# A change to a kernel

A Trainium2 kernel in raw Bass. Each change is traced through the code before it is run; then its result is given, and at the end why.

## The inputs

From the reference program:

~~~python
D_MODEL = 1024
BATCH = 1
SEQ = 1024
DEPTH = 1
DEC_BATCH = 8
DEC_SEQ = 4
PAST_LEN = 512
PAGE_SIZE = 128
MIX_WIDTH = D_MODEL
GDN_WIDTH = MIX_WIDTH // 2
GDN_HEADS = 4
GDN_DK = GDN_WIDTH // GDN_HEADS
GDN_DV = GDN_WIDTH // GDN_HEADS
GDN_CONV = 4
GDN_CHUNK = 64
DIFF_WIDTH = MIX_WIDTH - GDN_WIDTH
DIFF_HEADS = 4
DIFF_DV = DIFF_WIDTH // DIFF_HEADS
DIFF_DQK = DIFF_DV // 2
Q_BLOCK = 128
D_FF = 2816
FFN_CONV = 3
EPS = 1e-6
COL_GDN_Z = 3 * GDN_WIDTH
COL_GDN_B = 4 * GDN_WIDTH
COL_GDN_A = COL_GDN_B + GDN_HEADS
COL_DIFF = COL_GDN_A + GDN_HEADS
IN_COLS = COL_DIFF + 3 * DIFF_WIDTH
kernel_name = 'hybrid_gdn_diffattn_step'
~~~

The reference program's inputs, by name, type and shape:

~~~text
x_prompt: float32 [1, 1024, 1024]
x_sample: float32 [8, 4, 1024]
state_gdn_conv: float32 [1, 8, 3, 1536]
state_gdn_S: float32 [1, 8, 4, 128, 128]
cache_k: float32 [1, 40, 128, 4, 128]
cache_v: float32 [1, 40, 128, 4, 128]
page_table: int32 [8, 4]
state_ffn_conv: float32 [1, 8, 2, 5632]
attn_norm_g: float32 [1, 1024]
w_in: float32 [1, 1024, 3592]
gdn_conv_w: float32 [1, 4, 1536]
gdn_A_log: float32 [1, 4]
gdn_dt_bias: float32 [1, 4]
gdn_out_norm_g: float32 [1, 128]
diff_q_norm_g: float32 [1, 64]
diff_k_norm_g: float32 [1, 64]
diff_lambda_q1: float32 [1, 64]
diff_lambda_k1: float32 [1, 64]
diff_lambda_q2: float32 [1, 64]
diff_lambda_k2: float32 [1, 64]
diff_subln_g: float32 [1, 128]
w_out: float32 [1, 1024, 1024]
ffn_norm_g: float32 [1, 1024]
w_up: float32 [1, 1024, 5632]
ffn_conv_w: float32 [1, 3, 5632]
ffn_conv_b: float32 [1, 5632]
w_down: float32 [1, 2816, 1024]
~~~

## The kernel

This version passes the check below. Parts that the changes do not touch are left out, as marked.

~~~python
import math
from contextlib import ExitStack
import concourse.bass as bass
from concourse import mybir
F32 = mybir.dt.float32
F32R = mybir.dt.float32r
BF16 = mybir.dt.bfloat16
I32 = mybir.dt.int32
ALU = mybir.AluOpType
ACT = mybir.ActivationFunctionType
AX = mybir.AxisListType
P = 128
D = 1024
KT = D // P
SEQ = 1024
NB = 8
NL = 4
NS = NB * NL
T = SEQ + NS
NG = 3
TG = T // NG
H = 4
# ... lines 23 to 61 left out
        at = (self.top + 31) // 32 * 32
# ... lines 63 to 73 left out
def hybrid_step(nc, i, o):
# ... lines 75 to 90 left out
    c = {
# ... lines 92 to 94 left out
        "gain": keep.sb("gain", [P, 4]),
# ... lines 96 to 141 left out
def norm_and_projection(nc, i, o, c, feat, ba, x_hi, x_lo, x_scratch, z_scratch, z_out, sem):
# ... lines 143 to 179 left out
    psum = [m.ps(f"proj{s}", [P, NG, 512]) for s in range(2)]
# ... lines 181 to 183 left out
    NJ = 4 * H * NG
# ... lines 185 to 189 left out
    squared, rooted, inverted, diag_made = (sem(f"x_{n}") for n in ("squared", "rooted", "inverted", "diag_made"))
# ... lines 191 to 205 left out
    sq_made, sq_hi_made, sq_lo_made, sq_summed, sq_rooted, root_inverted, normed = (
        sem(f"h_{x}") for x in ("sq_made", "sq_hi_made", "sq_lo_made", "sq_summed", "sq_rooted", "root_inverted", "normed"))
# ... lines 208 to 222 left out
    def job(j):
        x, h, g = j // (H * NG), j // NG % H, j % NG
        if x == 0:
            return h, g, DH ** -0.5, 0
        if x == 1:
            return 4 * H + h, g, c["gain"][:, 3:4], 1
        if x == 2:
            return H + h, g, 1.0, 0
        return 3 * H + h, g, c["gain"][:, 2:3], 1
    def jobs_in(n, g):
        k = NG * (n - K0 - 2) + g
# ... lines 234 to 238 left out
    def pieces_in(n, g):
        k = NG * (n - Q0) + g
# ... lines 241 to 245 left out
    slots = [(n, g) for n in range(K0, NTILE) for g in range(NG)]
    uses = [use for at in slots for use in [("job", j) for j in jobs_in(*at)] + [("rows", p) for p in pieces_in(*at)]]
# ... lines 248 to 251 left out
    def bank_is_free(pe, kind, x):
# ... lines 253 to 255 left out
        elif uses[u][0] == "job":
# ... lines 257 to 272 left out
    with nc.Block() as block:
        @block.sync
        def _(sp):
# ... lines 276 to 311 left out
            for n in range(K0, NTILE):
# ... lines 313 to 319 left out
                if n >= Q0 + 2:
                    for g in range(NG):
                        for p in pieces_in(n - 2, g):
                            store_rows(sp, p)
            for n in (NTILE - 2, NTILE - 1):
                for g in range(NG):
# ... lines 326 to 333 left out
        def _(pool):
# ... lines 335 to 364 left out
            def square(j):
# ... lines 366 to 368 left out
                elif t < 4 * H:
# ... lines 370 to 391 left out
        def _(act):
# ... lines 393 to 397 left out
            def root_of(t):
# ... lines 399 to 403 left out
                nc.scalar.activation(rms[0:n, t:t + 1], square_sum[0:n, t:t + 1], ACT.Sqrt, bias=c["eps"][0:n, 0:1], scale=1.0
                                     ).then_inc(rooted, 1)
# ... lines 406 to 471 left out
            def square_root(j):
                _, _, _, e = job(j)
                act.wait_ge(sq_summed, j + 1)
                if j >= 2:
                    act.wait_ge(normed, j - 1)
# ... lines 477 to 493 left out
            for n in range(K0, NTILE):
                s = n % 2
                if n == K0:
                    for g in range(NG):
# ... lines 498 to 501 left out
                if n < V0 or Q0 <= n < Z0:
# ... lines 503 to 507 left out
                    nc.scalar.copy(feat[:, t, :].rearrange("p (g t) -> p g t", g=NG), psum[s][:, :, 0:TG]).then_inc(evacuated, 1)
                elif n < Q0:
# ... lines 510 to 512 left out
                    nc.scalar.copy(buf[:, n - V0, 0:T].rearrange("p (g t) -> p g t", g=NG), psum[s][:, :, 0:TG]).then_inc(evacuated, 1)
                else:
# ... lines 515 to 518 left out
                    nc.scalar.copy(acc[s][:, 0:T].rearrange("p (g t) -> p g t", g=NG), psum[s][:, :, 0:TG]).then_inc(evacuated, 1)
# ... lines 520 to 531 left out
        def _(dve):
# ... lines 533 to 539 left out
            def inverse(t):
                n = rows_of(t)
                dve.wait_ge(rooted, t + 1)
# ... lines 543 to 563 left out
            for j, scale in enumerate((DH ** 0.5, (1.0 - LAM_INIT) * DH ** 0.5, 1.0, HALF ** 0.5)):
                nc.vector.tensor_scalar(c["gain"][:, j:j + 1], psum[0][:, 0, 2 * KT + j:2 * KT + j + 1], scale, None,
# ... lines 566 to 633 left out
            def head_scale(j):
                t, g, gain, _ = job(j)
# ... lines 636 to 639 left out
                nc.vector.scalar_tensor_tensor(out=x, in0=x, scalar=gain, in1=root[j % 2][:, :], op0=ALU.mult, op1=ALU.mult
                                               ).then_inc(normed, 1)
# ... lines 642 to 663 left out
        def _(pe):
# ... lines 665 to 722 left out
            def tile(n, s):
                pe.wait_ge(split_lo, done(n))
                pe.wait_ge(evacuated, done(n - 2))
                for g in range(NG):
# ... lines 727 to 739 left out
            def turn_gates():
                pe.wait_ge(ba_kept, NG)
# ... lines 742 to 766 left out
            def turn_rows(p):
# ... lines 768 to 771 left out
                if p == NT + 1:
                    pe.wait_ge(normed, 2 * H * NG)
# ... lines 774 to 778 left out
            for n in range(K0, NTILE):
# ... lines 780 to 782 left out
                for g in range(NG):
                    mm = project_group(nc, psum[s][:, g, 0:TG], g, w_hi[s], w_lo[s], x_hi, x_lo)
                    if g == NG - 1:
# ... lines 786 to 797 left out
def chunk_masks(nc, m, sem, n, name):
# ... lines 799 to 801 left out
    def emit(pool):
        blocks = n // NL if n == NS else 1
        width = n // blocks
# ... lines 805 to 808 left out
        for t, fill in ((up, 0.0), (far, NEG)):
            v = t[:, :].rearrange("p (b l) -> p b l", b=blocks)
            pool.affine_select(out=v, in_=v, compare_op=ALU.is_ge, fill=fill, base=0, pattern=[[width, blocks], [1, width]],
                               channel_multiplier=-1).then_inc(ready, 1)
            k += 1
            if blocks > 1:
                pool.wait_ge(ready, k)
                pool.affine_select(out=v, in_=v, compare_op=ALU.is_ge, fill=fill, base=0,
                                   pattern=[[-width, blocks], [0, width]], channel_multiplier=1).then_inc(ready, 1)
# ... lines 818 to 843 left out
def delta_and_attention(nc, i, o, c, feat, ba, key_in, at_scratch, dd_scratch, z_out, S_out, sem):
# ... lines 845 to 853 left out
    S = pair_of("c_S", W4)
# ... lines 855 to 874 left out
    score = [m.ps(f"a_score{x}", [P, SEQ]) for x in range(2)]
# ... lines 876 to 935 left out
    def cols(h, b, at=0):
# ... lines 937 to 955 left out
    with nc.Block() as block:
# ... lines 957 to 1049 left out
        def _(pe):
# ... lines 1051 to 1093 left out
            def turn_keys(n):
                if n == 0:
                    pe.wait_ge(KE_ready, 1)
                elif n == 1:
# ... lines 1098 to 1199 left out
            def scores(a):
# ... lines 1201 to 1206 left out
                for k0 in range(0, n - P, 512):
                    k1 = min(n - P, k0 + 512)
                    for x in range(2):
                        nc.tensor.matmul(score[x][:, k0:k1], q[x], feat[half[x], 4 * H + h, k0:k1], start=True, stop=True)
                for x in range(2):
                    nc.tensor.matmul(score[x][:, n - P:n], q[x], feat[half[x], 4 * H + h, n - P:n], start=True, stop=False)
                for x in range(2):
                    nc.tensor.matmul(score[x][:, n - P:n], ident16[:, :], far16[:, :], start=False, stop=True).then_inc(scored, 1)
# ... lines 1215 to 1291 left out
        def _(act):
# ... lines 1293 to 1304 left out
            def exps(a, x):
                n = (units[a][1] + 1) * P
                act.wait_ge(maxed, 2 * a + x + 1)
                nc.scalar.activation(e[a % NE][x][:, 0:n], score[x][:, 0:n], ACT.Exp, bias=nmax[:, a % NE, x:x + 1],
# ... lines 1309 to 1370 left out
        def _(dve):
# ... lines 1372 to 1437 left out
            def maxima(a):
                n = (units[a][1] + 1) * P
                dve.wait_ge(scored, 2 * a + 2)
                for x in range(2):
                    nc.vector.tensor_reduce(out=nmax[:, a % NE, x:x + 1], in_=score[x][:, 0:n], axis=AX.X, op=ALU.max,
# ... lines 1443 to 1492 left out
def sample_stage(nc, i, o, c, feat, ba, key_in, z_scratch, S_out, o_hi, o_lo, sem):
# ... lines 1494 to 1522 left out
    NBT = 2
# ... lines 1524 to 1528 left out
    keyT = [over_split.sb("p_keyT0", [P, H, PAST]), m_low.sb("p_keyT1", [P, H, PAST])]
    val_wide = [m_low.sb(f"p_val{b}", [P, NPG, GW]) for b in range(4, NV)]
    v_new = m_low.sb("p_v_new", [NS, GW])
    QS = NR + RW
    q_pad = [m_low.sb(f"p_q{t}", [P, H * SB * QS]) for t in range(NBT)]
    q_few = [m.sb(f"p_q_few{t}", [P, H * SB * RW]) for t in range(NBT)]
    zero16 = m.sb("p_zero16", [P, P], BF16)
    e = [m.sb(f"p_e{t}", [P, PAST + NS]) for t in range(NBT)]
    fresh = [m.sb(f"p_fresh{t}", [P, NS]) for t in range(NBT)]
    mapT = m_low.sb("p_mapT", [P, NPG, P])
    mapT_new = m.sb("p_mapTn", [NS, P])
    out_rows = [e[t][:, 0:GW] for t in range(NBT)]
    stat = [m.sb(f"p_stat{t}", [P, 8]) for t in range(NBT)]
    maskT = over_raw.sb("p_maskT", [NS, NBT, P])
    mask_few = mapT[0:NS, 0, 0:NBT * NR].rearrange("p (t r) -> p t r", t=NBT)
    mask = m.sb("p_mask", [P, NBT, NS])
    sign_row = m.sb("p_sign_row", [1, P])
    sign = m.sb("p_sign", [P, 1])
    NH = 2 * H
    SET = 4
    sq = [late.sb(f"o_sq{x}", [P, TG]) for x in range(2)] + [e[x][:, 0:TG] for x in range(2)]
    sq_few = [sq[t][:, 0:H * SB * NL].rearrange("p (h n) -> p h n", h=H) for t in range(NBT)]
    o_junk = sq[0][:, 0:DH]
    roots_few = [m.sb(f"o_roots_few{t}", [P, H, SB * NL]) for t in range(NBT)]
    strip = late.sb("o_strip", [P, NS + 1])
    spread_r = late.sb("o_spread_r", [P, NH, P], F32R)
    o_eps = m.sb("o_eps", [P, 1])
    z_few = late.sb("o_z_few", [P, H, NS])
    roots = late.sb("o_roots", [P, TG])
    roots_hi = [late.sb(f"o_roots_hi{x}", [P, TG], F32R) for x in range(2)]
    roots_lo = [late.sb(f"o_roots_lo{x}", [P, TG], F32R) for x in range(2)]
    head_out = [feat[:, t if t < H else 2 * H + t, :] for t in range(NH)]
    zT = feat[:, 4 * H:5 * H, 0:SEQ]
    GROUPS = [slice(0, TG), slice(TG, 2 * TG), slice(2 * TG, SEQ), slice(SEQ, T)]
    bank_a, bank_b = m.ps("s_bank_a", [P, 512]), m.ps("s_bank_b", [P, 512])
    key_ps = [m.ps(f"p_key_ps{x}", [P, 512]) for x in range(2)]
    score = [m.ps(f"p_score{t}", [P, 512]) for t in range(NBT)]
    fresh_ps = [m.ps(f"p_fresh_ps{t}", [P, 512]) for t in range(NBT)]
    state_in, state_out = sem("s_state_in"), sem("s_state_out")
    masks_ready, rows_ready, zero_made, pe_done = (sem(f"s_{n}") for n in ("masks_ready", "rows_ready", "zero_made", "pe_done"))
    act_done, dve_done, q_rows_put, decayed = (sem(f"s_{n}") for n in ("act_done", "dve_done", "q_rows_put", "decayed"))
    PE = {n: k + 1 for k, n in enumerate("first kv_turned A AA DT w vn qS o S0 S1 S2 S3 S4 S5 S6 S7 o_turned".split())}
    SC = {n: k + 1 for k, n in enumerate("gb e_row eg ET w o_sq o o_root".split())}
    DV = {n: k + 1 for k, n in enumerate(
        "fold w_zero q_zero far own arg dec KE AT PT nbeg kbg kdec vb I_AT A I_AA DT vn spread0 spread1 "
        "S0 S1 S2 S3 S4 S5 S6 S7 o_inverse o_scaled".split())}
    k_in, vn_in = [sem(f"p_k_in{s}") for s in range(NK)], sem("p_vn_in")
    v_in = [sem(f"p_v_in{b}") for b in range(NB)]
    made, setup_ps, setup_sb, q_put = sem("p_made"), sem("p_setup_ps"), sem("p_setup_sb"), sem("p_q_put")
    key_turned, key_kept = ([sem(f"p_{n}{x}") for x in range(2)] for n in ("key_turned", "key_kept"))
    scored, fresh_scored, masked, max_parts, maxed, expd, summed, inverse, weight, weighted, map_turned, map_kept, multiplied, out_kept, out_turned, out_added = (
        sem("p_" + n) for n in ("scored fresh_scored masked max_parts maxed expd summed inverse weight weighted map_turned "
                                "map_kept multiplied out_kept out_turned out_added").split())
    w_in, w_high = [sem(f"o_w_in{n}") for n in range(2)], sem("o_w_high")
    gated_few, head_high = sem("o_gated_few"), sem("o_head_high")
    z_in, z_few_in, z_made, strip_zero, strip_made, spread_made = (
        sem(f"o_{x}") for x in ("z_in", "z_few_in", "z_made", "strip_zero", "strip_made", "spread_made"))
    squared, sq_summed, totalled, rooted, inverted, hi_done, lo_done, spread_done, normed, gated = (
        sem(f"o_{x}") for x in ("squared", "sq_summed", "totalled", "rooted", "inverted", "hi_done", "lo_done", "spread", "normed", "gated"))
    few_squared, few_summed, few_rooted, few_inverted, few_normed = (
        sem(f"o_few_{x}") for x in ("squared", "summed", "rooted", "inverted", "normed"))
    def mine(h):
        return slice(h * NS, (h + 1) * NS)
    AT_EROW, AT_GB, AT_ROW, AT_LATER, AT_KK, AT_KQ = 0, P, P + NS, P + 2 * NS, P + 3 * NS, P + 4 * NS
    def first_cols(at, n=NS):
        return bank_a[:, at:at + n]
    def own_tokens(ap):
        return ap.rearrange("p h (b r) -> p h b r", r=WP)[:, :, :, 0:NL]
    def of_sample(ap, h, b):
        return ap[:, h, b * NS:(b + 1) * NS]
    def value(b, j):
        if b < 4:
            return feat[:, H + 2 * b + j // 2, j % 2 * GW:(j % 2 + 1) * GW]
        if b >= NV:
            return key_in[(b - 1) % NK][:, j, :]
        return val_wide[b - 4][:, j, :]
    def width(g):
# ... lines 1606 to 1611 stand in the diff
        return x // 4 * 2 + x % 2, x // 2 % 2
    def rows_of_state(x):
        h, half = head_and_half(x)
        return state[:, :, :].rearrange("p (b h) v -> p b h v", h=H)[:, half * 4:half * 4 + 4, h, :]
    b_gate = ba[0:NS, NT, 0:H]
    g_gate = ba[0:NS, NT, H:2 * H]
    q, k, v = (feat[:, x * H:(x + 1) * H, SEQ:T] for x in range(3))
    def few(t):
        return feat[:, 3 * H:4 * H, SEQ + t * SB * NL:SEQ + (t + 1) * SB * NL]
    with nc.Block() as block:
        @block.sync
        def _(sp):
            sp.dma_start(state[:, :, :], i["state_gdn_S"][0].rearrange("b h k v -> k (b h) v")).then_inc(state_in, 16)
            for b in range(NK, NB):
                sp.wait_ge(key_turned[1], 2 * (b - NK + 1))
                for j in range(NPG):
                    sp.dma_start(key_in[b % NK][j:PAGE:NPG, :, :], load_page(sp, i, c, "cache_k", b, j)).then_inc(k_in[b % NK], 16)
                if b == NK:
                    sp.dma_start(v_new[:, :], o["v_sample"].rearrange("a b l h d -> (a b l) (h d)")).then_inc(vn_in, 16)
                    sp.dma_start(z_few[:, :, :], z_scratch[:, :, SEQ:T]).then_inc(z_few_in, 16)
                    sp.dma_start(zT, z_scratch[:, :, 0:SEQ]).then_inc(z_in, 16)
            for b in range(NV, NB):
                for x in range(2):
                    sp.wait_ge(key_turned[x], 2 * b)
                for j in range(NPG):
                    sp.dma_start(key_in[(b - 1) % NK][j:PAGE:NPG, :, :], load_page(sp, i, c, "cache_v", b, j)).then_inc(v_in[b], 16)
            sp.wait_ge(dve_done, DV["S7"])
            sp.wait_ge(decayed, H)
            for n in range(2):
                sp.dma_start(c["w_raw"][n][:, :, :], i["w_out"][0].rearrange("(k p) n -> p k n", p=P)[:, :, n * P:(n + 1) * P]).then_inc(w_in[n], 16)
            sp.dma_start(o["gdn_S_sample"][0].rearrange("b h k v -> k (b h) v"), state[:, :, :]).then_inc(state_out, 16)
            sp.wait_ge(state_out, 16)
            sp.wait_ge(w_in[1], 16)
        @block.gpsimd
        def _(pool):
            for t, fill in ((up, 1.0), (far_wide, 0.0), (later, 1.0)):
                pool.memset(t[:, :], fill).then_inc(masks_ready, 1)
            pool.wait_ge(masks_ready, 3)
            for t, n, fill in ((up, NS, 0.0), (far_wide, P, NEG)):
                v_ = t[:, :].rearrange("p (b l) -> p b l", l=NL)
                pool.affine_select(out=v_, in_=v_, compare_op=ALU.is_ge, fill=fill, base=0, pattern=[[NL, n // NL], [1, NL]],
                                   channel_multiplier=-1).then_inc(masks_ready, 1)
            v_ = later[:, :].rearrange("p (b l) -> p b l", l=NL)
            pool.affine_select(out=v_, in_=v_, compare_op=ALU.is_ge, fill=0.0, base=-1, pattern=[[-NL, NB], [-1, NL]],
                               channel_multiplier=1).then_inc(masks_ready, 1)
            pool.wait_ge(masks_ready, 6)
            for t, n, fill in ((up, NS, 0.0), (far_wide, P, NEG)):
                v_ = t[:, :].rearrange("p (b l) -> p b l", l=NL)
                pool.affine_select(out=v_, in_=v_, compare_op=ALU.is_ge, fill=fill, base=0, pattern=[[-NL, n // NL], [0, NL]],
                                   channel_multiplier=1).then_inc(masks_ready, 1)
            v_ = later[:, :].rearrange("p (b l) -> p b l", l=NL)
            pool.affine_select(out=v_, in_=v_, compare_op=ALU.is_ge, fill=0.0, base=NL - 1, pattern=[[NL, NB], [0, NL]],
                               channel_multiplier=-1).then_inc(masks_ready, 1)
            pool.wait_ge(masks_ready, 9)
            nc.gpsimd.tensor_tensor(row_g[:, :, :], over(up[:, :], 1, R), over(g_gate, 2, R), ALU.mult).then_inc(rows_ready, 1)
            nc.gpsimd.tensor_tensor(row_b[:, :, :], over(c["ident"][0:NS, 0:NS], 1, R), over(b_gate, 2, R), ALU.mult
                                    ).then_inc(rows_ready, 1)
            pool.memset(zero16[:, :], 0.0).then_inc(zero_made, 1)
            pool.memset(strip[:, :], 0.0).then_inc(strip_zero, 1)
            pool.memset(o_eps[:, :], DH * EPS).then_inc(strip_zero, 1)
            pool.wait_ge(strip_zero, 2)
            pool.memset(strip[:, 1:2], 1.0).then_inc(strip_made, 1)
            for t in (q_pad[0][:, :], q_pad[1][:, :], mask_few):
                pool.memset(t, 0.0).then_inc(made, 1)
            pool.wait_ge(made, 3)
            for t in range(NBT):
                for x in range(2):
                    lo = x * HALF
                    dst = q_pad[t][lo:lo + HALF, :].rearrange("p (h s r) -> p h s r", h=H, s=SB)[:, :, :, x * NL:(x + 1) * NL]
                    src = feat[lo:lo + HALF, 3 * H:4 * H, SEQ + t * SB * NL:SEQ + (t + 1) * SB * NL]
                    ins = nc.gpsimd.tensor_copy(dst, src.rearrange("p h (s l) -> p h s l", s=SB))
                ins.then_inc(q_put, 1)
            for t in range(NBT):
                pool.wait_ge(q_put, NBT)
                nc.gpsimd.tensor_copy(q_few[t][:, :].rearrange("p (a r) -> p a r", r=RW),
                                      q_pad[t][:, :].rearrange("p (a r) -> p a r", r=QS)[:, :, 0:RW]).then_inc(q_put, 1)
# ... lines 1688 to 1720 left out
            def gate(g):
                for t in range(H):
                    pool.wait_ge(normed, NH * g + t + 1)
# ... lines 1724 to 1730 left out
        def _(pe):
# ... lines 1732 to 1749 left out
                        mm = nc.tensor.matmul(bank_b[mine(h), x * DH:(x + 1) * DH], rows[:, h, :], c["ident"][:, :], start=True, stop=True)
                mm.then_inc(pe_done, 1)
            def delta_turn_A():
                pe.wait_ge(dve_done, DV["PT"])
                for h in range(H):
                    mm = nc.tensor.matmul(bank_a[mine(h), 0:NS], AT[mine(h), :], c["ident"][mine(h), mine(h)], start=True, stop=True)
                mm.then_inc(pe_done, 1)
            def delta_square_A():
                pe.wait_ge(dve_done, DV["A"])
                for h in range(H):
                    mm = nc.tensor.matmul(bank_a[mine(h), 0:NS], AT[mine(h), :], A[mine(h), :], start=True, stop=True)
                mm.then_inc(pe_done, 1)
            def delta_invert():
                pe.wait_ge(dve_done, DV["I_AA"])
                pe.wait_ge(zero_made, 1)
                nc.tensor.matmul(bank_a[:, 0:P], zero16[:, :], zero16[:, :], start=True, stop=False)
                for h in range(H):
                    mm = nc.tensor.matmul(bank_a[mine(h), mine(h)], I_AA[mine(h), :], I_AT[mine(h), :], start=False, stop=True)
                mm.then_inc(pe_done, 1)
            def delta_solve():
                pe.wait_ge(dve_done, DV["DT"])
                nc.tensor.matmul(bank_a[:, 0:P], kbg[:, :], DT[:, :], start=True, stop=True).then_inc(pe_done, 1)
            def delta_state():
                nc.tensor.matmul(bank_b[:, 0:DH], DT[:, :], vb[:, :], start=True, stop=False)
                pe.wait_ge(act_done, SC["w"])
                pe.wait_ge(state_in, 16)
                for b in range(NB):
                    for h in range(H):
                        mm = nc.tensor.matmul(bank_b[mine(h), 0:DH], of_sample(w_pad, h, b), state[:, b * H + h, :],
                                              start=False, stop=(b == NB - 1))
                mm.then_inc(pe_done, 1)
                pe.wait_ge(q_rows_put, 1)
                for b in range(NB):
                    for h in range(H):
                        mm = nc.tensor.matmul(bank_a[mine(h), 0:DH], of_sample(q_rows, h, b), state[:, b * H + h, :],
                                              start=(b == 0), stop=False)
                mm.then_inc(pe_done, 1)
            def delta_out():
                pe.wait_ge(dve_done, DV["vn"])
                for h in range(H):
                    mm = nc.tensor.matmul(bank_a[mine(h), 0:DH], PT[mine(h), :], vn[mine(h), :], start=False, stop=True)
                mm.then_inc(pe_done, 1)
            def delta_next(x):
                for y in (x, x + 1):
                    h, half = head_and_half(y)
                    if y < 2:
                        pe.wait_ge(dve_done, DV["spread1"])
                        pe.wait_ge(act_done, SC["o"])
                    else:
                        pe.wait_ge(dve_done, DV[f"S{y - 2}"])
                    nc.tensor.matmul(S_bank(y)[:, :], kdec[mine(h), :], spread[mine(h), half, :, :], start=True, stop=True
                                     ).then_inc(pe_done, 1)
            def turn_delta():
                pe.wait_ge(dve_done, DV["o_scaled"])
                nc.tensor.transpose(bank_b[:, 0:P], o_rows[:, :], c["ident"][:, :]).then_inc(pe_done, 1)
            def sum_few(t):
                pe.wait_ge(few_squared, t + 1)
                nc.tensor.matmul(key_ps[t][:, 0:H * SB * NL], c["ones"][:, :], sq_few[t], start=True, stop=True).then_inc(few_summed, 1)
            def set_up():
                pe.wait_ge(made, 9)
                for t in range(NBT):
                    nc.tensor.transpose(fresh_ps[1][:, t * NS:(t + 1) * NS], maskT[:, t, :], c["ident"][0:NS, 0:NS])
                nc.tensor.matmul(fresh_ps[0][:, 0:1], sign_row[:, :], c["ones"][0:1, 0:1], start=True, stop=True).then_inc(setup_ps, 1)
            def turn_keys(b, spreads=None):
                s = b % NK
                if b >= NK:
                    pe.wait_ge(k_in[s], NPG * 16 * (b // NK))
                for h in range(H):
                    if 2 * b + h // 2 >= 1:
                        pe.wait_ge(key_kept[h % 2], 2 * b + h // 2)
                    for j in range(NPG):
                        mm = nc.tensor.transpose(key_ps[h % 2][:, j * PAGE:(j + 1) * PAGE], key_in[s][:, j, h * DH:(h + 1) * DH],
                                                 c["ident"][:, :])
                    mm.then_inc(key_turned[h % 2], 1)
                    if spreads is not None:
                        spread_roots(spreads + h)
            def score_keys(b):
# ... lines 1827 to 1832 stand in the diff
                    pe.wait_ge(key_kept[x], 2 * b + 2)
                pe.wait_ge(q_put, t + 1)
                for h in range(H):
                    at = h * SB * QS + s * NR
                    mm = nc.tensor.matmul(score[t][h * NR:(h + 1) * NR, :], q_pad[t][:, at:at + NR], keyT[b % 2][:, h, :],
                                          start=False, stop=(s == SB - 1))
                mm.then_inc(scored, 1)
# ... lines 1840 to 1847 stand in the diff
                mm.then_inc(fresh_scored, 1)
            def turn_map(t):
                pe.wait_ge(weighted, t + 1)
                for j in range(NPG):
                    nc.tensor.transpose(score[t][:, j * P:(j + 1) * P], e[t][:, j * PAGE:(j + 1) * PAGE], c["ident"][:, :])
                nc.tensor.transpose(fresh_ps[t][0:NS, 0:P], e[t][:, PAST:PAST + NS], c["ident"][:, :]).then_inc(map_turned, 1)
            def multiply(t, between=()):
                pe.wait_ge(map_kept, t + 1)
                pe.wait_ge(vn_in, 16)
                nc.tensor.matmul(score[t][:, :], mapT_new[:, :], v_new[:, :], start=True, stop=False)
                for s in range(SB):
                    pe.wait_ge(v_in[t * SB + s], NPG * 16)
                for j in range(NPG):
                    for s in range(SB):
                        mm = nc.tensor.matmul(score[t][s * NR:(s + 1) * NR, :], mapT[:, j, s * NR:(s + 1) * NR],
                                              value(t * SB + s, j), start=False, stop=(j == NPG - 1))
                    if j == 1:
                        for step in between:
                            step()
                mm.then_inc(multiplied, 1)
            def turn_out(t):
                pe.wait_ge(out_kept, t + 1)
                for h in range(H):
                    mm = nc.tensor.transpose(fresh_ps[t][:, h * P:(h + 1) * P], out_rows[t][:, h * DH:(h + 1) * DH], c["ident"][:, :])
                mm.then_inc(out_turned, 1)
            def sum_heads(g):
                n = width(g)
                pe.wait_ge(strip_made, 1)
                pe.wait_ge(zero_made, 1)
                if 1 <= g < NG:
                    pe.wait_ge(rooted, g)
                nc.tensor.matmul(total(g)[:, 0:n], zero16[:, :], over(zero16[:, 0:NS], 1, [P, n // NS, NS]), start=True, stop=False)
                for t in range(NH):
                    pe.wait_ge(squared, NH * g + t + 1)
                    x = sq[t % SET][:, 0:n]
                    at = (t % SET) * NS
                    nc.tensor.matmul(total(g)[at:at + NS, 0:n], strip[:, 1 - t // SET:1 - t // SET + NS], x,
                                     start=False, stop=(t >= SET)).then_inc(sq_summed, 1)
            def spread_roots(use):
                g, t = use // NH, use % NH
                n = width(g)
# ... lines 1889 to 1897 stand in the diff
            delta_first()
            delta_turns()
            delta_turn_A()
            sum_heads(0)
            set_up()
            pe.wait_ge(setup_sb, 2)
            for b in range(NB):
                if b == 0:
                    delta_square_A()
                if b == 1:
                    delta_solve()
                if b == 4:
                    delta_next(0)
                if b == 5:
                    delta_next(4)
                if b == 0:
                    turn_keys(1)
                elif b + 1 < NB:
                    turn_keys(b + 1, SET * (b - 1))
                if b == 0:
                    delta_invert()
                if b == 2:
                    delta_state()
                if b == 3:
                    delta_out()
                if b == 4:
                    delta_next(2)
                if b == 5:
                    delta_next(6)
                score_keys(b)
                if b < 2:
                    sum_heads(b + 1)
                if b % SB == SB - 1:
                    score_fresh(b // SB)
                if b == SB + 1:
                    turn_map(0)
            multiply(0)
            turn_map(1)
            turn_out(0)
            multiply(1, (turn_delta, lambda: sum_few(0)))
            turn_out(1)
            sum_few(1)
        @block.scalar
        def _(act):
            nc.scalar.preload_act_table(ACT.Exp)
            def square(g, t):
                u = NH * g + t
                if u >= SET:
                    act.wait_ge(sq_summed, u - SET + 1)
                nc.scalar.activation(sq[t % SET][:, 0:width(g)], head_out[t][:, GROUPS[g]], ACT.Square).then_inc(squared, 1)
            def keep_keys(b, first=False):
                for h in (0, 2):
                    act.wait_ge(key_turned[0], 2 * b + h // 2 + 1)
                    if b >= 2 and h == 0:
                        act.wait_ge(scored, b - 1)
                    nc.scalar.copy(keyT[b % 2][:, h, :], key_ps[0][:, :]).then_inc(key_kept[0], 1)
                    if first:
                        square(0, h)
                        square(0, h + 1)
            def exps(t):
                act.wait_ge(maxed, t + 1)
                nc.scalar.activation(e[t][:, 0:PAST], score[t][:, :], ACT.Exp, bias=stat[t][:, 2:3], scale=1.0,
                                     accum_out=stat[t][:, 3:4])
                nc.scalar.activation(e[t][:, PAST:PAST + NS], fresh[t][:, :], ACT.Exp, bias=stat[t][:, 2:3], scale=1.0,
                                     accum_out=stat[t][:, 4:5]).then_inc(expd, 1)
            def keep_out(t):
                act.wait_ge(multiplied, t + 1)
                nc.scalar.copy(out_rows[t], score[t][:, :]).then_inc(out_kept, 1)
            def root(g):
                act.wait_ge(sq_summed, NH * (g + 1))
                if g:
                    act.wait_ge(lo_done, g)
                nc.scalar.activation(roots[:, 0:width(g)], total(g)[:, 0:width(g)], ACT.Sqrt, bias=o_eps[:, :], scale=1.0
                                     ).then_inc(rooted, 1)
            def high(g):
                act.wait_ge(inverted, g + 1)
                if g >= 2:
                    act.wait_ge(spread_done, NH * (g - 1))
                nc.scalar.copy(roots_hi[g % 2][:, 0:width(g)], roots[:, 0:width(g)]).then_inc(hi_done, 1)
# ... lines 1977 to 1984 left out
            for t in range(SET, NH):
# ... lines 1986 to 1988 left out
            for b in range(NB):
# ... lines 1990 to 1998 left out
                if b < 2:
                    for t in range(SET):
                        square(b + 1, t)
                    high(b)
                    for t in range(SET, NH):
# ... lines 2004 to 2011 left out
                if b == 3:
                    high(2)
                    act.wait_ge(pe_done, PE["o"])
                    act.wait_ge(sq_summed, NH * NG)
# ... lines 2016 to 2037 left out
            act.wait_ge(gated, H * NG)
# ... lines 2039 to 2043 left out
        def _(dve):
# ... lines 2045 to 2090 left out
                nc.vector.tensor_tensor(I_AA[:, :], bank_a[:, 0:NS], fold[:, :], ALU.add).then_inc(dve_done, 1)
            def delta_inverted():
                dve.wait_ge(pe_done, PE["DT"])
                nc.vector.tensor_copy(DT[:, :], bank_a[:, 0:P]).then_inc(dve_done, 1)
            def delta_new():
                dve.wait_ge(pe_done, PE["vn"])
                nc.vector.tensor_copy(vn[:, :], bank_b[:, 0:DH]).then_inc(dve_done, 1)
            def spread_values():
                dve.wait_ge(dve_done, DV["vn"])
                W = [P, NB // 2, DH]
                for half in range(2):
                    nc.vector.tensor_tensor(spread[:, half, :, :], over(vn[:, :], 1, W), over(own[:, half * 4:half * 4 + 4], 2, W),
                                            ALU.mult).then_inc(dve_done, 1)
            def delta_norm():
                dve.wait_ge(act_done, SC["o_root"])
                nc.vector.reciprocal(o_root[:, :], o_root[:, :]).then_inc(dve_done, 1)
                dve.wait_ge(dve_done, DV["o_inverse"])
                nc.vector.tensor_scalar(o_rows[:, :], o_rows[:, :], o_root[:, :], None, ALU.mult).then_inc(dve_done, 1)
            def delta_gate():
                dve.wait_ge(pe_done, PE["o_turned"])
                dve.wait_ge(z_made, H + 1)
                nc.vector.scalar_tensor_tensor(out=feat[:, 0:H, SEQ:T], in0=bank_b[:, 0:P].rearrange("p (h t) -> p h t", h=H),
                                               scalar=c["gain"][:, 0:1], in1=z_few[:, :, :], op0=ALU.mult, op1=ALU.mult
                                               ).then_inc(gated_few, 1)
            def norm_few(t):
                dve.wait_ge(few_rooted, t + 1)
                nc.vector.reciprocal(roots_few[t][:, :, :], roots_few[t][:, :, :]).then_inc(few_inverted, 1)
                dve.wait_ge(few_inverted, t + 1)
                nc.vector.scalar_tensor_tensor(out=few(t), in0=few(t), scalar=c["gain"][:, 1:2], in1=roots_few[t][:, :, :],
                                               op0=ALU.mult, op1=ALU.mult).then_inc(few_normed, 1)
            def add_state(x):
                dve.wait_ge(pe_done, PE[f"S{x}"])
                dve.wait_ge(decayed, head_and_half(x)[0] + 1)
                rows = rows_of_state(x)
                nc.vector.tensor_tensor(rows, S_bank(x)[:, :].rearrange("p (b v) -> p b v", v=DH), rows, ALU.add).then_inc(dve_done, 1)
            def maxes(t):
                dve.wait_ge(fresh_scored, t + 1)
                nc.vector.tensor_tensor(fresh[t][:, :], fresh_ps[t][:, 0:NS], mask[:, t, :], ALU.add).then_inc(masked, 1)
                nc.vector.tensor_reduce(out=stat[t][:, 0:1], in_=score[t][:, :], axis=AX.X, op=ALU.max)
                dve.wait_ge(masked, t + 1)
                nc.vector.tensor_reduce(out=stat[t][:, 1:2], in_=fresh[t][:, :], axis=AX.X, op=ALU.max).then_inc(max_parts, 1)
                dve.wait_ge(max_parts, t + 1)
                nc.vector.tensor_reduce(out=stat[t][:, 2:3], in_=stat[t][:, 0:2], axis=AX.X, op=ALU.max, negate=True).then_inc(maxed, 1)
            def weigh(t):
                dve.wait_ge(expd, t + 1)
                nc.vector.tensor_tensor(stat[t][:, 5:6], stat[t][:, 3:4], stat[t][:, 4:5], ALU.add).then_inc(summed, 1)
                dve.wait_ge(summed, t + 1)
                nc.vector.reciprocal(stat[t][:, 6:7], stat[t][:, 5:6]).then_inc(inverse, 1)
                dve.wait_ge(inverse, t + 1)
                nc.vector.tensor_tensor(stat[t][:, 7:8], stat[t][:, 6:7], sign[:, :], ALU.mult).then_inc(weight, 1)
                dve.wait_ge(weight, t + 1)
                nc.vector.tensor_scalar(e[t][:, :], e[t][:, :], stat[t][:, 7:8], None, ALU.mult).then_inc(weighted, 1)
            def keep_map(t):
                dve.wait_ge(map_turned, t + 1)
                if t:
                    dve.wait_ge(multiplied, t)
                for j in range(NPG):
                    nc.vector.tensor_copy(mapT[:, j, :].rearrange("p (s h r) -> p h s r", s=SB, h=H),
                                          score[t][:, j * P:(j + 1) * P].rearrange("p (h s r) -> p h s r", h=H, s=SB))
                nc.vector.tensor_copy(mapT_new[:, :].rearrange("p (s h r) -> p h s r", s=SB, h=H),
                                      fresh_ps[t][0:NS, 0:P].rearrange("p (h s r) -> p h s r", h=H, s=SB)).then_inc(map_kept, 1)
            def add_rows(t):
                dve.wait_ge(out_turned, t + 1)
                for h in range(H):
                    own_rows = fresh_ps[t][:, h * P:(h + 1) * P].rearrange("p (s a x l) -> p s a l x", s=SB, x=2, l=NL)[:, :, h]
                    dst = feat[:, 3 * H + h, SEQ + t * SB * NL:SEQ + (t + 1) * SB * NL].rearrange("p (s l) -> p s l", l=NL)
                    nc.vector.tensor_reduce(out=dst, in_=own_rows, axis=AX.X, op=ALU.add).then_inc(out_added, 1)
            def invert(g):
                dve.wait_ge(rooted, g + 1)
                nc.vector.reciprocal(roots[:, 0:width(g)], roots[:, 0:width(g)]).then_inc(inverted, 1)
            def low(g):
                n = width(g)
                dve.wait_ge(hi_done, g + 1)
                nc.vector.tensor_tensor(roots_lo[g % 2][:, 0:n], roots[:, 0:n], r32(roots_hi[g % 2][:, 0:n]), ALU.subtract
                                        ).then_inc(lo_done, 1)
            def norm(use):
# ... lines 2167 to 2173 stand in the diff
            delta_first()
            delta_by_token()
            delta_turned_A()
            for x in range(2):
                nc.vector.tensor_copy(spread_r[:, x * SET:(x + 1) * SET, :], over(c["ident"][:, x:P:NS], 2, [P, SET, P])
                                      ).then_inc(spread_made, 1)
            dve.wait_ge(setup_ps, 1)
            nc.vector.tensor_copy(mask[:, :, :].rearrange("p t k -> p (t k)"), fresh_ps[1][:, 0:NBT * NS]).then_inc(setup_sb, 1)
            nc.vector.tensor_copy(sign[:, :], fresh_ps[0][:, 0:1]).then_inc(setup_sb, 1)
            for b in range(NB):
                if b == 0:
                    delta_squared_A()
                if b == 1:
                    low(0)
                if b == 2:
                    low(1)
                if b == 3:
                    delta_new()
                    spread_values()
                if b == 4:
                    maxes(0)
                    low(2)
                    add_state(0)
                    add_state(1)
                if b == 5:
                    add_state(4)
                    add_state(5)
                if b == 0:
                    keep_keys(1)
                elif b + 1 < NB:
                    keep_keys(b + 1, SET * (b - 1))
                if b == 0:
                    delta_inverted()
                    invert(0)
                if b == 1:
                    invert(1)
                if b == 2:
                    invert(2)
                if b == 4:
                    add_state(2)
                    add_state(3)
                    weigh(0)
                if b == 5:
                    add_state(6)
                    add_state(7)
                    keep_map(0)
            maxes(1)
            weigh(1)
            keep_map(1)
            add_rows(0)
            delta_norm()
            dve.wait_ge(w_high, 1)
            nc.vector.tensor_tensor(c["w_lo"][0][:, :, :], c["w_raw"][0][:, :, :], r32(c["w_hi"][0][:, :, :]), ALU.subtract)
            delta_gate()
            norm_few(0)
            dve.wait_ge(head_high, 1)
            nc.vector.tensor_tensor(o_lo[:, 0, :], head_out[0], r32(o_hi[:, 0, :]), ALU.subtract)
            add_rows(1)
            norm_few(1)
    m.free()
def output_and_mlp(nc, i, o, c, feat, o_hi, o_lo, o_at, feat_at, w_at, h_scratch, g_scratch, x_scratch, sem):
    m = Memory(nc, c["free"])
    hT = feat[:, H:3 * H, :]
    head_out = [feat[:, t if t < H else 2 * H + t, :] for t in range(2 * H)]
    raw, w_hi, w_lo = c["w_raw"], c["w_hi"], c["w_lo"]
    NRW = NB * F_PAD + CF + 1
    Q = 11
    NO = 2 * KT
    HK, HB = KT // 2, T // 2
    HQ = HB // 2
    PROMPT2 = SEQ - HB
    NP = 7
    WR = 5
    TB = 88
    NTB = HB // TB
    OPB = 4 * HK * HB * 2
    def operand(name, at, n, width, parts):
        return tuple(m.at(f"{name}_{x}", [P, parts, width], F32R, at + (x == "lo") * n) for x in ("hi", "lo"))
# ... lines 2252 to 2274 left out
    bank = [pair[b // 2][:, b % 2, :] for b in range(8)]
# ... lines 2276 to 2308 left out
    STEPS = [(g, k) for g in range(NG) for k in KS[g]]
# ... lines 2310 to 2329 left out
    totalled, rooted, inverted, diag_made, spread = (sem(f"hn_{x}") for x in ("totalled", "rooted", "inverted", "diag_made", "spread"))
# ... lines 2331 to 2340 left out
    c_in = [sem(f"dn_c_in{g}") for g in range(NG)]
# ... lines 2342 to 2368 left out
    with nc.Block() as block:
        @block.sync
        def _(sp):
# ... lines 2372 to 2428 left out
            def load_w(u):
# ... lines 2430 to 2432 left out
                elif x:
# ... lines 2434 to 2451 left out
            for u in range(3, len(STEPS)):
# ... lines 2453 to 2464 left out
                for g in range(NG):
# ... lines 2466 to 2528 left out
        def _(act):
# ... lines 2530 to 2544 left out
            def roots(x):
                act.wait_ge(totalled, x + 1)
                at = slice(x * NTB, (x + 1) * NTB)
                nc.scalar.activation(root[:, at], bank[7][0:TB, 480 + x * NTB:480 + (x + 1) * NTB], ACT.Sqrt, bias=c["eps"][0:TB, :], scale=1.0
                                     ).then_inc(rooted, 1)
            def x_high(name, j):
# ... lines 2551 to 2557 left out
                elif name == "P5":
                    act.wait_ge(t1_made, j + 1)
                    src = t1[:, j, :]
                elif name == "P4":
# ... lines 2562 to 2661 left out
            def b_high(u):
# ... lines 2663 to 2675 left out
                elif s == 0:
                    act.wait_ge(up_lo, NP * FT)
                elif s == 1:
                    act.wait_ge(multiplied, turn(LAST, "P2") + 1)
                elif s < 6:
# ... lines 2681 to 2717 left out
            for x, (what, f) in enumerate(Y_ORDER):
# ... lines 2719 to 2723 left out
                elif what == "few":
# ... lines 2725 to 2728 left out
        def _(dve):
# ... lines 2730 to 2757 left out
            def inverse(x):
                at = slice(x * NTB, (x + 1) * NTB)
                dve.wait_ge(rooted, x + 1)
# ... lines 2761 to 2772 left out
            def x_low(name, j):
# ... lines 2774 to 2777 left out
                elif name == "P5":
                    src = t1[:, j, :]
                elif name == "P4":
# ... lines 2781 to 2971 left out
        def _(pe):
# ... lines 2973 to 3075 left out
            def b_free(g, f):
                if g:
                    pe.wait_ge(b_kept, KT * (g - 1) + f + 1)
                elif f == 0:
                    pe.wait_ge(kept_11, FT)
                elif f == 2:
                    pe.wait_ge(kept, 5 * LAST + 4)
                elif f == 4:
                    pe.wait_ge(kept, 5 * FT)
                elif f == 6:
# ... lines 3086 to 3103 left out
            def turn_y(x):
# ... lines 3105 to 3114 left out
                elif what == "few":
# ... lines 3116 to 3161 left out
~~~

## The check

Each version is built for the chip and then run in the instruction-level simulator with its race detector on. The run must end, and the outputs must be finite and agree with the reference within bounds. A version can fail by a data race, a semaphore race, a deadlock, NaN or inf, wrong values, a read of memory that it has not written, or a refusal by the build. The simulator fills memory that was never written with NaN and refuses most reads of bytes that still belong to an earlier tile.

## Change 1, to the kernel above

~~~diff
--- before.py
+++ after.py
@@ -1606,6 +1606,13 @@
         return GROUPS[g].stop - GROUPS[g].start
     def total(g):
         return score[1]
+    def spread_of(use):
+        n = width(use // NH)
+        if use % 2 and use < 3 * SET:
+            return fresh_ps[0][:, 0:n]
+        if use % 2 and use < 4 * SET:
+            return score[1][:, 0:n]
+        return fresh_ps[1][:, 0:n]
     def S_bank(x):
         return (bank_b, bank_a)[x % 2]
     def head_and_half(x):
@@ -1827,6 +1834,7 @@
                 t, s = b // SB, b % SB
                 if b == SB:
                     pe.wait_ge(rooted, NG)
+                    pe.wait_ge(normed, 4 * SET)
                 if s == 0:
                     nc.tensor.matmul(score[t][:, :], zero16[:, :], over(zero16[:, :], 1, [P, 4, P]), start=True, stop=False)
                 for x in range(2):
@@ -1840,8 +1848,7 @@
             def score_fresh(t):
                 pe.wait_ge(setup_sb, 2)
                 pe.wait_ge(q_put, NBT + t + 1)
-                if t == 1:
-                    pe.wait_ge(normed, NH * NG)
+                pe.wait_ge(normed, NH * NG if t else 3 * SET)
                 for h in range(H):
                     mm = nc.tensor.matmul(fresh_ps[t][h * NR:(h + 1) * NR, 0:NS], q_few[t][:, h * NR:(h + 1) * NR], feat[:, 4 * H + h, SEQ:T],
                                           start=True, stop=True)
@@ -1889,9 +1896,13 @@
                 if t == 0:
                     pe.wait_ge(lo_done, g + 1)
                     pe.wait_ge(spread_made, 2)
-                if use >= 1:
+                if use == 3 * SET + 1:
+                    pe.wait_ge(rooted, NG)
+                if use >= 2 * SET * 2:
                     pe.wait_ge(normed, use)
-                at = fresh_ps[1][:, 0:n]
+                elif use >= 2:
+                    pe.wait_ge(normed, use - 1)
+                at = spread_of(use)
                 nc.tensor.matmul(at, spread_r[:, t, :], roots_hi[g % 2][:, 0:n], start=True, stop=False)
                 nc.tensor.matmul(at, spread_r[:, t, :], roots_lo[g % 2][:, 0:n], start=False, stop=True).then_inc(spread_done, 1)
             turn_keys(0)
@@ -2167,7 +2178,7 @@
                 g, t = use // NH, use % NH
                 dve.wait_ge(spread_done, use + 1)
                 x = head_out[t][:, GROUPS[g]]
-                nc.vector.scalar_tensor_tensor(out=x, in0=x, scalar=c["gain"][:, t // H:t // H + 1], in1=fresh_ps[1][:, 0:width(g)],
+                nc.vector.scalar_tensor_tensor(out=x, in0=x, scalar=c["gain"][:, t // H:t // H + 1], in1=spread_of(use),
                                                op0=ALU.mult, op1=ALU.mult).then_inc(normed, 1)
             delta_masks()
             keep_keys(0)
~~~

### Trace

1. Diff hunks in order.
 - Hunk 1 adds `spread_of(use)`, which returns columns 0:n of `fresh_ps[0]`, `score[1]` or `fresh_ps[1]`.
 - Hunk 2 adds `pe.wait_ge(normed, 4 * SET)` (16) to `score_keys(4)`, beside `rooted >= NG`.
 - Hunk 3 makes `score_fresh(0)` wait for `normed >= 12`. `score_fresh(1)` keeps `normed >= 24`.
 - Hunk 4 changes `spread_roots`. Use 13 waits for `rooted >= 3`. Uses from 16 wait for `normed >= use`, and uses 2 to 15 wait for `normed >= use - 1`. The destination becomes `spread_of(use)`.
 - Hunk 5 makes DVE `norm` read `spread_of(use)`.

2. Constants: T = 1056, TG = 352, NH = 8, SET = 4, NG = 3. The widths of groups 0, 1 and 2 are 352, 352 and 320. Each fits the 512 fp32 columns of one bank. `turn_keys(b + 1, SET * (b - 1))` emits uses 0-3 at b=1, 4-7 at b=2, 8-11 at b=3, 12-15 at b=4, 16-19 at b=5 and 20-23 at b=6. Even uses go to `fresh_ps[1]`. Odd uses 1 to 11 go to `fresh_ps[0]`, 13 and 15 to `score[1]`, and 17 to 23 to `fresh_ps[1]`. PE and DVE call the same function with the same `use`, so writer and reader agree on the bank.

3. Can a spread overwrite a bank that DVE still reads?
 - Use 2 (`fresh_ps[1]`) waits for normed >= 1, so use 0 has been read.
 - Use 3 (`fresh_ps[0]`) waits for 2, so use 1 has been read.
 - Use 12 (`fresh_ps[1]`) waits for 11, which covers use 10.
 - Use 14 waits for 13, which covers use 12.
 - Use 15 (`score[1]`) waits for 14, which covers use 13.
 - Use 16 waits for 16, so uses 14 and 15 are both finished. Use 17 shares the bank with 16 and waits for 17, and this continues to use 23, which waits for 23.

 In each case the wait covers the last reader of that bank. While DVE reads one bank, PE writes the other. The Trainium skill's PSUM page raises a collision only for the same bank and quadrant, so this overlap is clean.

4. Uses 0 and 1 have no normed wait. What occupied their banks? `set_up` writes maskT transposes into `fresh_ps[1]` and the sign column into `fresh_ps[0]`. DVE copies both, each copy incrementing `setup_sb`. PE runs `pe.wait_ge(setup_sb, 2)` ahead of the b loop, so both reads are complete before use 0 at b=1.

5. `fresh_ps[0]` changes hands at b=3. PE issues uses 8-11 in `turn_keys(4, 8)`, then `delta_out`, `score_keys(3)` and `score_fresh(0)`. The last spread there is use 11, and its read is counted by normed = 12. `normed >= 12` is exactly `3 * SET`, so the `start=True` matmuls start after that read. Later accesses to this bank (`maxes(0)`, `turn_map(0)`, `keep_map(0)`, `turn_out(0)`, `add_rows(0)`) follow that point, and no spread from use 12 on goes there.

6. `score[1]` is also `total(g)`. Could use 13 destroy sums that ACT has not read? `sum_heads(2)` is issued on PE at b=1. `root(2)` reads the bank and makes `rooted` 3. Use 13 at b=4 waits for `rooted >= NG`, and use 15 follows it on PE. The root reads are therefore complete. Some ACT lines are left out, but the old b=4 zero matmul into the same bank relied on this same count.

7. `score_keys(4)` opens `score[1]` with a 512-column zero matmul, `start=True`. Uses 13 and 15 must have been read first: their counts are 14 and 16, and the new wait asks for 16. That `start=True` clears the bits of the whole bank and overwrites all the columns, so nothing left in 0:352 enters the scores. `score[0]` is never a spread target, so keys 0 to 3 are unaffected.

8. Accumulation within a spread: the hi matmul has `start=True` and the lo matmul `start=False`, back to back in one bank. No other group is open there. `fresh_ps[0]` has none before `score_fresh(0)`, `score[1]` none between `sum_heads(2)` and `score_keys(4)`, and `fresh_ps[1]` none before `score_fresh(1)`.

9. Do the added waits close a cycle?
 - `score_fresh(0)` needs normed 12. DVE reaches it in its b=3 `keep_keys(4, 8)`, ahead of `maxes(0)` at b=4, which is what waits for `fresh_scored`. Before that, DVE needs PE["vn"] from PE's b=2.
 - Use 13 needs rooted 3. DVE `invert(2)` at b=2 already needed that count. `root(2)` needs lo_done 2 from `low(1)`, early in DVE's b=2, so it does not depend on PE's b=4.
 - `score_keys(4)` needs normed 16. DVE at b=4 runs `maxes(0)`, `low(2)`, `add_state(0)`, `add_state(1)`, then `keep_keys(5, 12)`. `low(2)` needs `high(2)`, which needs inverted 3 and spread_done 8, both earlier. `add_state(0)` and `add_state(1)` need `delta_next(0)`, issued before `turn_keys(5, 12)`. `add_state(2)` stands after the norms, and its matmuls in `delta_next(2)` stand before `score_keys(4)`.

 The body of DVE `keep_keys` is left out. Its argument shows that it receives the four uses of each trip. The spread waits inside `turn_keys` only became weaker, apart from the rooted one just traced, so they add no cycle there.

10. Does running a use ahead expose `roots_hi`/`roots_lo`? Group 2 reuses slot 0. `high(2)` waits for `spread_done >= 8`, meaning that all group-0 matmuls have finished. `low(2)` waits for `hi_done >= 3`, after that. Group 1 uses slot 1, and its first use 8 waits for lo_done 2. The guard on the reused slot, `spread_done >= 8`, counts PE completions, so the extra lead does not weaken it.

11. Semaphore meaning: `spread_done` is incremented only by PE matmuls, which complete in program order by the Trainium skill's TensorE page. `norm` waits for use + 1, and a count of use + 2 implies the needed one. `normed` comes from the DVE queue alone, a strict FIFO, so each threshold names a fixed prefix. The pool's `gate` thresholds are unchanged.

12. Operand legality: `scalar_tensor_tensor` still has one PSUM tensor input (in1) with x in SBUF, both of width(g). The matmul output is fp32 in a single bank. `spread_of` is defined in the stage before its callers run, and `width`, `NH` and `SET` exist at call time. `pe.wait_ge(normed, NH * NG if t else 3 * SET)` parses as 24 or 12.

13. Weighing: no fault was met. The riskiest new access is use 13 writing `score[1]` between the head totals and the sample scores. It is closed by `pe.wait_ge(rooted, NG)` on one side and `pe.wait_ge(normed, 4 * SET)` on the other. The return to a single bank at use 16 is closed by `normed >= use`. What remains uncertain is the hidden order inside `keep_keys` and the hidden ACT lines. The forecast is a pass with unchanged values.

Verdict before the run: it passes the check (chance of passing: 93 in 100).

### Result

The version passed the check. It also gave the right result on a Trainium2 chip.

## Why change 1 passed

A near version failed with a data race:

~~~text
PsumBankConflict: PSUM bank conflict (core 0): DVE READ(p_fresh_ps0) and the earlier PE WRITE(p_fresh_ps0) both use PSUM bank 6, partitions 0-31, and nothing orders them: the earlier instruction is PE instruction #4087 and engine DVE is only synchronized with PE instructions through #4078.
Prior Instruction I-9166 :  PE Matmult wait:S[p_q_put]>=3 out=[dt.float32@p_fresh_ps0_set:[[512, 32], [1, 32]]] in=[dt.float32@feat_58_set+17920:[[21120, 128], [1, 32]], dt.float32@p_q_few0_7943_set:[[128, 128], [1, 32]]] start_tensor_calc=True stop_tensor_calc=True tile_size=(128, 32) tile_position=(0, 0) 
[cut]
~~~

From that version to this one:

~~~diff
--- before.py
+++ after.py
@@ -1609,5 +1609,9 @@
     def spread_of(use):
         n = width(use // NH)
-        return fresh_ps[0][:, 5 * NS:5 * NS + n] if use % 2 else fresh_ps[1][:, 0:n]
+        if use % 2 and use < 3 * SET:
+            return fresh_ps[0][:, 0:n]
+        if use % 2 and use < 4 * SET:
+            return score[1][:, 0:n]
+        return fresh_ps[1][:, 0:n]
     def S_bank(x):
         return (bank_b, bank_a)[x % 2]
@@ -1831,4 +1835,5 @@
                 if b == SB:
                     pe.wait_ge(rooted, NG)
+                    pe.wait_ge(normed, 4 * SET)
                 if s == 0:
                     nc.tensor.matmul(score[t][:, :], zero16[:, :], over(zero16[:, :], 1, [P, 4, P]), start=True, stop=False)
@@ -1844,6 +1849,5 @@
                 pe.wait_ge(setup_sb, 2)
                 pe.wait_ge(q_put, NBT + t + 1)
-                if t == 1:
-                    pe.wait_ge(normed, NH * NG)
+                pe.wait_ge(normed, NH * NG if t else 3 * SET)
                 for h in range(H):
                     mm = nc.tensor.matmul(fresh_ps[t][h * NR:(h + 1) * NR, 0:NS], q_few[t][:, h * NR:(h + 1) * NR], feat[:, 4 * H + h, SEQ:T],
@@ -1893,5 +1897,9 @@
                     pe.wait_ge(lo_done, g + 1)
                     pe.wait_ge(spread_made, 2)
-                if use >= 2:
+                if use == 3 * SET + 1:
+                    pe.wait_ge(rooted, NG)
+                if use >= 2 * SET * 2:
+                    pe.wait_ge(normed, use)
+                elif use >= 2:
                     pe.wait_ge(normed, use - 1)
                 at = spread_of(use)
~~~

The place most easily broken is `fresh_ps[0]` at b=3. PE issues spreads 8 to 11, and use 11 targets that bank. After `delta_out` and `score_keys(3)`, `score_fresh(0)` writes its 32 columns into the same bank. DVE may still be reading use 11 in `norm`. The new `pe.wait_ge(normed, NH * NG if t else 3 * SET)` asks for 12, which is exactly the read of use 11.

The near version waited on `normed` only `if t == 1`, so score_fresh(0) had no wait on DVE's read of use 11. Its message names DVE READ(p_fresh_ps0) against PE #4087, a `p_q_few0` matmul of score_fresh(0), with DVE synchronized through #4078. Use 11 is the likely reader. Its second matmul, four of `delta_out` and four of `score_keys(3)` put the first fresh matmul nine later, as the two numbers are.

Placing the spreads at `5 * NS` kept the columns disjoint from 0:32 but not the bank. The deciding rule comes from the message and the Trainium skill's PSUM page: accesses by two engines are ordered by bank and quadrant, not by address. Odd uses from 12 on also leave this bank now, so none follows score_fresh(0) there.

The trace in hindsight. The forecast was right. Step 5 decided it: `normed >= 12` is exactly `3 * SET`, the read of use 11, and this is the wait whose absence raced in the near version. Step 13 ranked use 13 in `score[1]` as riskiest. That access is guarded by the lines it quotes, but the near run points to `fresh_ps[0]`. Steps 6 and 9 leaned on left-out ACT lines and on the left-out body of DVE `keep_keys`; the passing run settles the doubt about a deadlock there.

To carry over. When a PSUM bank is lent to a second producer to double-buffer, check that every later writer of that bank waits for the last borrowed read, even at disjoint columns. Count that read's semaphore value exactly.
